# Reworking the S1 key layout so one Vector instruction covers both heads, and rehousing the LoRA weights, diagonals and inverse tiles

A Trainium2 kernel in Tile, reviewed for correctness before it was run.

## The reference

~~~python
import jax, jax.numpy as jnp
from jax import lax
import numpy as np
D_MODEL = 2048
BATCH = 1
SEQ = 256
DEPTH = 2
N_A_LAYERS = DEPTH // 2
N_B_LAYERS = DEPTH - N_A_LAYERS
RWKV_HEAD_DIM = 64
RWKV_HEADS = D_MODEL // RWKV_HEAD_DIM
DECAY_LORA = max(32, int(round(1.8 * D_MODEL ** 0.5 / 32)) * 32)
AAA_LORA = max(32, int(round(1.8 * D_MODEL ** 0.5 / 32)) * 32)
GATE_LORA = max(32, int(round(0.6 * D_MODEL ** 0.8 / 32)) * 32)
N_MIX = 6
GN_EPS = 64e-5
L2_EPS = 1e-12
HEAD_DIM = 64
N_Q_HEADS = D_MODEL // HEAD_DIM
N_KV_HEADS = max(1, N_Q_HEADS // 8)
Q_PER_KV = N_Q_HEADS // N_KV_HEADS
WINDOW = 128
BLOCK = 128
ROPE_THETA = 10000.0
D_FF = 4 * D_MODEL
RMS_EPS = 1e-6
kernel_name = "yoco_rwkv7_swa_sink_hybrid"
def rms_norm(x, gain):
    xf = x.astype(jnp.float32)
    y = xf * lax.rsqrt(jnp.mean(xf * xf, axis=-1, keepdims=True) + RMS_EPS)
    return (y * gain.astype(jnp.float32)).astype(x.dtype)
def rope(x, pos):
    half = x.shape[-1] // 2
    inv_freq = jnp.power(ROPE_THETA, -jnp.arange(half, dtype=jnp.float32) / half)
    ang = pos.astype(jnp.float32)[:, None] * inv_freq[None, :]
    cos = jnp.cos(ang)[None, :, None, :]
    sin = jnp.sin(ang)[None, :, None, :]
    xf = x.astype(jnp.float32)
    x1, x2 = xf[..., :half], xf[..., half:]
    return jnp.concatenate([x1 * cos - x2 * sin, x2 * cos + x1 * sin], axis=-1).astype(x.dtype)
def squared_relu_mlp(xn, w_up, w_down):
    return jnp.square(jax.nn.relu(xn @ w_up)) @ w_down
def wkv7_scan(r, decay, k, v, a, b):
    bsz, _, h, n = r.shape
    def step(S, inp):
        r_t, w_t, k_t, v_t, a_t, b_t = inp
        sa = jnp.einsum('bhvk,bhk->bhv', S, a_t)
        S = S * w_t[:, :, None, :] + sa[..., None] * b_t[:, :, None, :] + v_t[..., None] * k_t[:, :, None, :]
        y_t = jnp.einsum('bhvk,bhk->bhv', S, r_t)
        return S, y_t
    xs = (jnp.moveaxis(r, 1, 0), jnp.moveaxis(decay, 1, 0), jnp.moveaxis(k, 1, 0),
          jnp.moveaxis(v, 1, 0), jnp.moveaxis(a, 1, 0), jnp.moveaxis(b, 1, 0))
    S0 = jnp.zeros((bsz, h, n, n), jnp.float32)
    _, y = lax.scan(step, S0, xs)
    return jnp.moveaxis(y, 0, 1)
def rwkv7_time_mix(xn, mix, w_rkv, w0, w1, w2, a0, a1, a2, g1, g2, k_k, k_a, r_k, ln_w, ln_b, w_out):
    bsz, t, c = xn.shape
    h, n = RWKV_HEADS, RWKV_HEAD_DIM
    f32 = jnp.float32
    xx = jnp.pad(xn[:, :-1], ((0, 0), (1, 0), (0, 0))) - xn
    lerp = lambda i: xn + xx * mix[i]
    r = lerp(0) @ w_rkv[0]
    k = lerp(1) @ w_rkv[1]
    v = lerp(2) @ w_rkv[2]
    w_log = -jax.nn.softplus(-(w0 + jnp.tanh(lerp(3) @ w1) @ w2).astype(f32)) - 0.5
    decay = jnp.exp(-jnp.exp(w_log))
    a = jax.nn.sigmoid((a0 + (lerp(4) @ a1) @ a2).astype(f32))
    g = jax.nn.sigmoid(lerp(5) @ g1) @ g2
    kk = (k * k_k).astype(f32).reshape(bsz, t, h, n)
    kk = kk / jnp.maximum(jnp.sqrt(jnp.sum(kk * kk, axis=-1, keepdims=True)), L2_EPS)
    k = k.astype(f32) * (1.0 + (a - 1.0) * k_a.astype(f32))
    rh = r.astype(f32).reshape(bsz, t, h, n)
    kh = k.reshape(bsz, t, h, n)
    vh = v.astype(f32).reshape(bsz, t, h, n)
    ah = a.reshape(bsz, t, h, n)
    y = wkv7_scan(rh, decay.reshape(bsz, t, h, n), kh, vh, -kk, kk * ah)
    mu = jnp.mean(y, axis=-1, keepdims=True)
    var = jnp.mean(jnp.square(y - mu), axis=-1, keepdims=True)
    y = (y - mu) * lax.rsqrt(var + GN_EPS)
    y = y * ln_w.astype(f32).reshape(h, n) + ln_b.astype(f32).reshape(h, n)
    y = y + jnp.sum(rh * kh * r_k.astype(f32), axis=-1, keepdims=True) * vh
    y = y.reshape(bsz, t, c).astype(xn.dtype)
    return (y * g) @ w_out
def banded_sink_attention(q, k, v, sinks):
    bsz, t, _, d = q.shape
    nb = t // BLOCK
    qb = q.reshape(bsz, nb, BLOCK, N_KV_HEADS, Q_PER_KV, d)
    kb = k.reshape(bsz, nb, BLOCK, N_KV_HEADS, d)
    vb = v.reshape(bsz, nb, BLOCK, N_KV_HEADS, d)
    padw = ((0, 0), (1, 0), (0, 0), (0, 0), (0, 0))
    k_band = jnp.concatenate([jnp.pad(kb[:, :-1], padw), kb], axis=2)
    v_band = jnp.concatenate([jnp.pad(vb[:, :-1], padw), vb], axis=2)
    s = jnp.einsum('bnqkgd,bnskd->bnkgqs', qb, k_band).astype(jnp.float32) * (d ** -0.5)
    qpos = jnp.arange(BLOCK)[:, None] + BLOCK
    kpos = jnp.arange(2 * BLOCK)[None, :]
    diff = qpos - kpos
    in_window = (diff >= 0) & (diff < WINDOW)
    not_pad = (jnp.arange(nb)[:, None, None] > 0) | (kpos[None] >= BLOCK)
    valid = in_window[None] & not_pad
    s = jnp.where(valid[None, :, None, None], s, -jnp.inf)
    sink = jnp.broadcast_to(
        sinks.astype(jnp.float32).reshape(N_KV_HEADS, Q_PER_KV)[None, None, :, :, None, None],
        s.shape[:-1] + (1,))
    p = jax.nn.softmax(jnp.concatenate([s, sink], axis=-1), axis=-1)[..., :-1]
    o = jnp.einsum('bnkgqs,bnskd->bnqkgd', p.astype(v.dtype), v_band)
    return o.reshape(bsz, t, N_Q_HEADS, d)
def swa_cross_layer(xn, k_shared, v_shared, pos, w_q, q_norm, sinks, w_o):
    bsz, t, _ = xn.shape
    q = (xn @ w_q).reshape(bsz, t, N_Q_HEADS, HEAD_DIM)
    q = rope(rms_norm(q, q_norm), pos)
    o = banded_sink_attention(q, k_shared, v_shared, sinks)
    return o.reshape(bsz, t, N_Q_HEADS * HEAD_DIM) @ w_o
def setup_inputs(seed: int = 0) -> dict:
    key = jax.random.key(seed)
    ks = list(jax.random.split(key, 40))
    f32 = jnp.float32
    nxt = lambda: ks.pop()
    nrm = lambda shape, scale: jax.random.normal(nxt(), shape, f32) * scale
    D, nA, nB = D_MODEL, N_A_LAYERS, N_B_LAYERS
    H, N = RWKV_HEADS, RWKV_HEAD_DIM
    return {
        "x": nrm((BATCH, SEQ, D), 1.0),
        "a_norm": 1.0 + nrm((nA, D), 0.02),
        "a_mix": jax.random.uniform(nxt(), (nA, N_MIX, D), f32),
        "a_w_rkv": nrm((nA, 3, D, D), D ** -0.5),
        "a_w0": jax.random.uniform(nxt(), (nA, D), f32, -6.0, 0.0),
        "a_w1": nrm((nA, D, DECAY_LORA), D ** -0.5),
        "a_w2": nrm((nA, DECAY_LORA, D), 0.1 * DECAY_LORA ** -0.5),
        "a_a0": nrm((nA, D), 0.5),
        "a_a1": nrm((nA, D, AAA_LORA), D ** -0.5),
        "a_a2": nrm((nA, AAA_LORA, D), 0.1 * AAA_LORA ** -0.5),
        "a_g1": nrm((nA, D, GATE_LORA), D ** -0.5),
        "a_g2": nrm((nA, GATE_LORA, D), GATE_LORA ** -0.5),
        "a_k_k": 0.85 + nrm((nA, D), 0.05),
        "a_k_a": 1.0 + nrm((nA, D), 0.05),
        "a_r_k": nrm((nA, H, N), 0.1),
        "a_ln_x_w": 1.0 + nrm((nA, D), 0.02),
        "a_ln_x_b": nrm((nA, D), 0.02),
        "a_w_out": nrm((nA, D, D), D ** -0.5),
        "mlp_norm": 1.0 + nrm((DEPTH, D), 0.02),
        "mlp_w_up": nrm((DEPTH, D, D_FF), D ** -0.5),
        "mlp_w_down": nrm((DEPTH, D_FF, D), D_FF ** -0.5),
        "kv_norm": 1.0 + nrm((D,), 0.02),
        "w_kv": nrm((D, 2 * N_KV_HEADS * HEAD_DIM), D ** -0.5),
        "k_norm": 1.0 + nrm((HEAD_DIM,), 0.02),
        "b_norm": 1.0 + nrm((nB, D), 0.02),
        "b_w_q": nrm((nB, D, N_Q_HEADS * HEAD_DIM), D ** -0.5),
        "b_q_norm": 1.0 + nrm((nB, HEAD_DIM), 0.02),
        "b_sinks": nrm((nB, N_Q_HEADS), 0.5),
        "b_w_o": nrm((nB, N_Q_HEADS * HEAD_DIM, D), (N_Q_HEADS * HEAD_DIM) ** -0.5),
    }
def reference(x, a_norm, a_mix, a_w_rkv, a_w0, a_w1, a_w2, a_a0, a_a1, a_a2, a_g1, a_g2,
              a_k_k, a_k_a, a_r_k, a_ln_x_w, a_ln_x_b, a_w_out,
              mlp_norm, mlp_w_up, mlp_w_down,
              kv_norm, w_kv, k_norm,
              b_norm, b_w_q, b_q_norm, b_sinks, b_w_o):
    bsz, t, _ = x.shape
    pos = jnp.arange(t, dtype=jnp.int32)
    h = x
    k_shared = None
    v_shared = None
    for layer in range(DEPTH):
        if layer < N_A_LAYERS:
            i = layer
            h = h + rwkv7_time_mix(rms_norm(h, a_norm[i]), a_mix[i], a_w_rkv[i], a_w0[i], a_w1[i], a_w2[i],
                                   a_a0[i], a_a1[i], a_a2[i], a_g1[i], a_g2[i], a_k_k[i], a_k_a[i],
                                   a_r_k[i], a_ln_x_w[i], a_ln_x_b[i], a_w_out[i])
        else:
            if layer == N_A_LAYERS:
                kv = rms_norm(h, kv_norm) @ w_kv
                k_s, v_s = jnp.split(kv, 2, axis=-1)
                k_shared = rope(rms_norm(k_s.reshape(bsz, t, N_KV_HEADS, HEAD_DIM), k_norm), pos)
                v_shared = v_s.reshape(bsz, t, N_KV_HEADS, HEAD_DIM)
            j = layer - N_A_LAYERS
            h = h + swa_cross_layer(rms_norm(h, b_norm[j]), k_shared, v_shared, pos,
                                    b_w_q[j], b_q_norm[j], b_sinks[j], b_w_o[j])
        h = h + squared_relu_mlp(rms_norm(h, mlp_norm[layer]), mlp_w_up[layer], mlp_w_down[layer])
    return h
_drawn_inputs = setup_inputs
def setup_inputs(seed=0):
    import zlib
    import numpy as np
    out = dict(_drawn_inputs(seed))
    spreads = {}
    factors = {'a_norm': 2.826,
     'a_w1': 8.0,
     'a_w2': 8.0,
     'a_k_k': 2.78,
     'a_ln_x_w': 5.281,
     'a_ln_x_b': 5.145,
     'kv_norm': 8.0,
     'k_norm': 8.0,
     'b_norm': 8.0,
     'b_q_norm': 8.0,
     'b_sinks': 64.0}
    for name, (base, spread) in spreads.items():
        noise = np.random.default_rng([zlib.crc32(name.encode()), seed]).standard_normal(out[name].shape)
        drawn = base * np.exp(spread * noise) if base else spread * noise
        out[name] = __import__('jax').numpy.asarray(drawn.astype(out[name].dtype))
    for name, factor in factors.items():
        out[name] = (out[name] * factor).astype(out[name].dtype)
    return out
~~~

## The kernel before

This version passed the check below.

Parts that the change does not touch are left out, as marked.

~~~python
import math
from collections import deque
from itertools import chain
from contextlib import ExitStack
import numpy as np
import concourse.bass as bass
import concourse.tile as tile
from concourse import mybir
F32 = mybir.dt.float32
F32R = mybir.dt.float32r
AF = mybir.ActivationFunctionType
ALU = mybir.AluOpType
AX = mybir.AxisListType
P = 128
T = 256
D = 2048
KT = D // P
NPAIR = 16
NCH = 4
FF = 8192
RMS_EPS = 1e-6
GN_EPS = 64e-5
EM = math.exp(-0.5)
NXA, NXB = 32, 16
F1 = (5.0, 0.7, 3.0, 2.5, 3.0)
FM = 1.4
FS = 1.3
SIDE = 0.6
LW = 17.0
LP = 4.5
M0 = 17
SUB = 12
PH, PR = 6, (5, 8)
PG = 4
PB = dict(acc=2, ps=2, mg=2, y=1, gn=1)
WB = dict(rv=3, bt=2, st=2, sv=2, ta=2, sq=2, ei=2, nr=2, mk=1)
VECS = ["a_norm", "mix0", "mix1", "mix2", "mix3", "mix4", "mix5", "w0", "a0", "k_k", "k_a", "r_k",
        "ln_w", "ln_b", "mlp_norm0", "kv_norm", "b_norm", "mlp_norm1"]
VI = {n: i for i, n in enumerate(VECS)}
def _consts():
    c = {}
    p = np.arange(P)
# ... lines 43 to 49 left out
    c["off16"] = (s // 32 == t // 32) & (s // 16 < t // 16)
    sm = np.ones((P, NCH, 65))
    sm[:, :, 0] = 0
    c["scan"] = sm.reshape(P, -1)
    return _pack(c)
def _consts2():
# ... lines 56 to 64 left out
    ang = np.arange(T, dtype=np.float32)[:, None] * inv[None, :]
    for nm, f in (("cos", np.cos), ("sin", np.sin)):
        v = f(ang.astype(np.float64)).astype(np.float32).reshape(2, P, half).transpose(1, 0, 2)
        c[nm] = v.reshape(P, 64)
    return _pack(c)
def _pack(c):
    at, parts, off = {}, [], 0
    for k, v in c.items():
        v = np.asarray(v, np.float32)
        at[k] = (off, v.shape[1])
        off += v.shape[1]
        parts.append(v)
    return np.ascontiguousarray(np.concatenate(parts, axis=1)), at
CST, CAT = _consts()
CST2, CAT2 = _consts2()
S1W = 7 * T + 4
def s1_views(x):
    def c3(a, w=64):
        return x[:, a:a + NCH * w].rearrange("p (c t) -> p c t", c=NCH)
    bk = x[:, 2 * T:4 * T].rearrange("p (c a t) -> p c a t", c=NCH, a=2)
    return c3(0), c3(T), bk, x[:, 4 * T:5 * T], c3(5 * T, 65), c3(6 * T + 4)
class K:
    def __init__(self, tc, d, out, stop=None, dbg=None):
        self.tc, self.nc, self.d, self.out, self.stop, self.dbg = tc, tc.nc, d, out, stop, dbg or {}
    def c(self, name):
        o, w = CAT[name]
        return self.cst[:, o:o + w]
# ... lines 92 to 97 left out
    def xlt(self, name, dt=F32R, tag="xa"):
        shape = [P, 2, T] if dt == F32R else [P, 512]
        return self.xl.tile(shape, dt, tag=tag, bufs=NXA if tag == "xa" else NXB, name=name)
    def t2(self, tag, name):
        return self.wk.tile([P, 512], F32, tag=tag, bufs=WB[tag], name=name)
    def ps(self, name, tag="ps"):
        return self.pp.tile([P, 512], F32, tag=tag, bufs=PB[tag], name=name)
    def acc(self, name):
        self.nacc += 1
        return self.ps(name, self.acc_tags[self.nacc % len(self.acc_tags)])
    def split(self, raw, q, name):
        return self.high_low(raw[q // 2][:, (q % 2) * 512:(q % 2 + 1) * 512], name)
    def high_low(self, src, name):
        nc = self.nc
        k, n = src.shape
        wh = self.wsp.tile([P, 512], F32R, tag="wh", name=f"wh_{name}")[:k, :n]
        wl = self.wsp.tile([P, 512], F32R, tag="wl", name=f"wl_{name}")[:k, :n]
# ... lines 115 to 117 left out
    def load(self, src, name):
        raws = []
        for a in range(0, src.shape[1], 1024):
            b = min(a + 1024, src.shape[1])
            raw = self.wraw.tile([P, 1024], F32, tag="raw", name=f"raw_{name}_{a}")
            self.nc.sync.dma_start(raw[:, :b - a], src[:, a:b])
            raws.append(raw)
        return raws
    def gemm_c(self, src, xt, name):
        nc = self.nc
        raw = self.load(src.rearrange("p k c -> p (k c)"), name)
        ps = self.acc(f"ps_{name}")
        for q in range(4):
            wh, wl = self.split(raw, q, f"{name}_{q}")
            with self.tc.manual_schedule(engines={mybir.EngineType.PE}):
                for j in range(4):
# ... lines 134 to 164 left out
    def rsqrt(self, v, n, name):
        y = self.sm.tile([P, n], F32, tag=f"ry{n}", bufs=2, name=f"y_{name}")
        self.nc.gpsimd.tensor_tensor(y, v, self.mhalf[:, :n], ALU.pow)
        return y
    def rstd(self, h, name, vector=False):
        nc = self.nc
        ss = self.sm.tile([P, 2, 4], F32, tag="ss", name=f"ss_{name}")
        for n in range(4):
            for t in range(2):
# ... lines 174 to 176 left out
                else:
                    junk = self.sm.tile([P, 512], mybir.dt.bfloat16, tag="junk", name=f"junk_{name}{t}{n}")
# ... lines 179 to 183 left out
        v = self.sm.tile([P, 2], F32, tag="ssv", name=f"v_{name}")
# ... lines 185 to 187 left out
    def rstd_row(self, rs, name):
        nc = self.nc
        ps = self.ps(f"rb_{name}")
        for t in range(2):
            dg = self.sm.tile([P, P], F32, tag="dg", name=f"dg_{name}{t}")
            nc.vector.tensor_scalar(dg, self.c("ident"), rs[:, t:t + 1], None, ALU.mult)
            nc.tensor.matmul(ps[:, t * P:(t + 1) * P], self.ones, dg, start=True, stop=True)
        rb = self.sm.tile([P, T], F32, tag="rb", name=f"rbs_{name}")
# ... lines 196 to 219 left out
    def run(self):
        tc, nc, d = self.tc, self.nc, self.d
        with ExitStack() as es:
            self.cp = es.enter_context(tc.tile_pool(name="cp", bufs=1))
            self.xl = es.enter_context(tc.tile_pool(name="xl", bufs=1))
            self.wraw = es.enter_context(tc.tile_pool(name="wraw", bufs=4))
            self.wsp = es.enter_context(tc.tile_pool(name="wsp", bufs=3))
            self.cst = self.cp.tile([P, CST.shape[1]], F32, name="cst")
            self.par = self.cp.tile([P, len(VECS) * KT], F32, name="par")
            self.ones = self.cp.tile([P, P], F32, name="ones")
# ... lines 230 to 233 left out
            self.mhalf = self.cp.tile([P, 8], F32, name="mhalf")
            h = None
            nc.vector.memset(self.mhalf, -0.5)
            self.pp = es.enter_context(tc.tile_pool(name="pp", bufs=1, space=bass.MemoryType.PSUM))
            self.nacc = 0
            for stop, accs, part in (("rwkv", ("acc",), self.rwkv_in_order),
# ... lines 240 to 243 left out
                with tc.tile_pool(name=f"sm{stop}", bufs=1) as self.sm:
# ... lines 245 to 276 left out
    def drain(self, gen):
        for _ in gen:
            pass
    def product(self, src, xt, name, done, bank="acc"):
        nc = self.nc
        src = src.rearrange("p k c -> p (k c)")
        ps = self.ps(f"ps_{name}", bank)
        for q in range(4):
            if q % 2 == 0:
                raw = self.load(src[:, 512 * q:512 * q + 1024], f"{name}_{q}")
            wh, wl = self.split(raw, q % 2, f"{name}_{q}")
            for j in range(4):
                kt = 4 * q + j
                nc.tensor.matmul(ps, wh[:, j * P:(j + 1) * P], xt[kt].rearrange("p a t -> p (a t)"),
                                 start=(kt == 0), stop=False, skip_group_check=True)
                nc.tensor.matmul(ps[:, :T], wl[:, j * P:(j + 1) * P], xt[kt][:, 0, :],
                                 start=False, stop=(kt == KT - 1), skip_group_check=True)
                if kt == KT - 1:
                    done(ps)
                yield 0.32
    def rwkv(self):
        tc, nc, d = self.tc, self.nc, self.d
        with ExitStack() as es:
            wk = es.enter_context(tc.tile_pool(name="wk", bufs=1))
            dr = es.enter_context(tc.tile_pool(name="dr", bufs=1, space=bass.MemoryType.DRAM))
            self.wk = wk
            self.queue, self.due, self.ob = deque(), 0.0, {}
            self.side, self.sdue = deque(), 0.0
            self.sp = [dr.tile([2, P, S1W - T], F32, name=f"sp{c}") for c in range(NPAIR // 2)]
            self.za = [dr.tile([64, 32, 64], F32, name=f"za{i}") for i in range(2)]
            self.zx = [dr.tile([4, 32, 32, 64], F32, name=f"zx{i}") for i in range(2)]
            hv = self.cp.tile([P, 4 * KT], F32, name="hv")
# ... lines 309 to 316 left out
            self.bones = self.cp.tile([P, P], F32R, name="bones")
            nc.vector.tensor_copy(self.bones, self.c("bones"))
            x = self.load_h0
            rs = self.rstd(x, "x", True)
            gm = self.cp.tile([P, 2 * KT], F32, name="gm")
            nc.vector.tensor_tensor(gm[:, KT:], pv("a_norm"), pv("mix1"), ALU.mult)
            nc.vector.tensor_tensor(gm[:, :KT], pv("a_norm"), gm[:, KT:], ALU.subtract)
            dgs = []
            for t in range(2):
                dgs.append(self.sm.tile([P, P], F32, tag="dgx", bufs=2, name=f"dgx{t}"))
                nc.vector.tensor_scalar(dgs[t], self.c("ident"), rs[:, t:t + 1], None, ALU.mult)
            xn = [None] * KT
            xps = [None] * (KT // 2)
            def transposes(g):
                xps[g] = ps = self.ps(f"xT{g}", ("ps", "ps", "y", "gn")[g % 4])
                for jj in range(2):
                    kt = 2 * g + jj
                    for t in range(2):
                        nc.tensor.matmul(ps[:, jj * T + t * P:jj * T + (t + 1) * P],
                                         x[t][kt // 4][:, (kt % 4) * P:(kt % 4 + 1) * P], dgs[t], start=True, stop=True)
            for g in range(4):
                transposes(g)
            def lerp(i, kt, dst):
                nc.vector.scalar_tensor_tensor(dst, xn[kt][:, T:], self.vec(f"mix{i}", kt), xn[kt][:, :T],
                                               ALU.mult, ALU.add)
            def lerp_pool(i, kt, dst):
                nc.scalar.activation(dst, xn[kt][:, T:], AF.Copy, scale=self.vec(f"mix{i}", kt))
                nc.gpsimd.tensor_tensor(dst, dst, xn[kt][:, :T], ALU.add)
            def lerp_hl(i, nm, kt, f):
                lf = wk.tile([P, T], F32, tag="lf", bufs=3, name=f"lf{nm}{kt}")
                f(i, kt, lf)
                o = self.xlt(f"l{nm}{kt}")
                nc.scalar.activation(o[:, 0, :], lf, AF.Copy)
                nc.vector.tensor_tensor(o[:, 1, :], lf, o[:, 0, :].bitcast(F32), ALU.subtract)
                return o
            def key_done(s):
                ks = self.t2("rv", f"k_{s}").rearrange("p (j t) -> p j t", j=2)
                return ks, [lambda ps, j=j: self.join(ks[:, j], ps, f"k{2 * s + j}") for j in range(2)]
            xk = [None] * KT
            kss = {}
            first = []
            for s in range(2):
                kss[s], done = key_done(s)
                for j in range(2):
                    first.append(self.product(d["wrkv"][1, 2 * s + j], xk, f"k{2 * s + j}", done[j], ("acc", "mg")[s]))
            def lora1(i, wname, m, nm, bank, lf_, tags, lfs=None):
                per = 1024 // m // 4 * 4
                groups = [(a, min(a + P, m)) for a in range(0, m, P)]
                ps = self.ps(f"ps_{nm}", bank)
                pss = [ps[:, T * j:T * j + T] for j in range(len(groups))]
                lfs = {} if lfs is None else lfs
                for kt in range(KT):
                    if kt % per == 0:
                        raw = self.load(d[wname][:, kt:kt + per, :].rearrange("p k c -> p (k c)"), f"{nm}{kt}")[0]
                    for k in range(kt, min(kt + 4, KT)):
                        if k not in lfs:
                            lfs[k] = self.t2(tags[k % len(tags)], f"lf{nm}{k}")[:, :T]
                            lf_(i, k, lfs[k])
                    lf = lfs[kt]
                    o = (kt % per) * m
                    for (a, b), ps in zip(groups, pss):
                        nc.tensor.matmul(ps[:b - a], raw[:, o + a:o + b], lf, start=(kt == 0 and a == 0),
                                         stop=(kt == KT - 1), skip_group_check=True)
                    if kt == KT - 1:
                        lora_out[nm] = pss
                    yield 0.43 * len(groups)
            lora_out = {}
            self.hwa = [wk.tile([96, 2, T], F32R, name=f"hwa{i}") for i in range(2)]
            loras = (lora1(3, "w1", 96, "w1", "ps", lerp_pool, ("st", "bt")),
                     lora1(4, "a1", 96, "a1", "ps", lerp, ("sv", "mk")))
            def lora_block(n):
                for _ in range(n):
                    for gen in loras:
                        next(gen)
            def first_lerp(i, kt, dst):
                src = xps[kt // 2][:, (kt % 2) * T:(kt % 2 + 1) * T]
# ... lines 393 to 395 left out
            for q in range(4):
                for kt in range(4 * q, 4 * q + 4):
# ... lines 398 to 400 left out
                    nc.scalar.activation(xn[kt][:, :T], src, AF.Copy, scale=self.vec("a_norm", kt))
                    nc.gpsimd.tensor_tensor(xn[kt][:, T + 1:], xn[kt][:, :T - 1], xn[kt][:, 1:T], ALU.subtract)
                    nc.gpsimd.tensor_scalar(xn[kt][:, T:T + 1], xn[kt][:, 0:1], -1.0, None, ALU.mult)
                if q < 2:
                    transposes(2 * q + 4)
                    transposes(2 * q + 5)
                if q == 3:
                    lora_block(8)
                for gen in first:
                    for j in range(4):
                        next(gen)
            for gen in first:
                self.drain(gen)
            lora_block(8)
            for gen in loras:
                self.drain(gen)
            hwa = self.pair2("sv", "hwa")[:96]
            nc.scalar.activation(hwa[:, 0], lora_out["w1"][0][:96], AF.Tanh)
            nc.scalar.activation(hwa[:, 1], lora_out["a1"][0][:96], AF.Copy)
            nc.scalar.activation(self.hwa[0], hwa, AF.Copy)
            nc.vector.tensor_tensor(self.hwa[1], hwa, self.hwa[0].bitcast(F32), ALU.subtract)
            lfg, gt = {}, {}
            def lerp_g(kt):
                if kt % 2 == 0:
                    gt[kt // 2] = self.xlt(f"lg{kt // 2}", F32)
                lfg[kt] = gt[kt // 2][:, kt % 2 * T:kt % 2 * T + T]
                lerp_pool(5, kt, lfg[kt])
            def g_lora():
                yield from lora1(5, "g1", 256, "g1", "acc", None, (), lfg)
                sg = self.pair2("rv", "sg")
                for j, gp in enumerate(lora_out["g1"]):
                    nc.scalar.activation(sg[:, j, :], gp, AF.Tanh, scale=0.5)
                nc.vector.tensor_scalar(sg, sg, 0.5, 0.5, ALU.mult, ALU.add)
                self.sg = [wk.tile([P, 2, T], F32R, name=f"sg{i}") for i in range(2)]
# ... lines 435 to 442 left out
            gl = g_lora()
            zero = self.t2("ei", "zero")
            tc.keep_in_program_order(nc.gpsimd.memset(zero, 0.0))
            for z in self.zx:
                for q in range(4):
                    nc.sync.dma_start(z.rearrange("b r q t -> (b r q t)").rearrange("(a p t) -> a p t", a=4, p=P)[q], zero)
            xr, xv = [None] * KT, [None] * KT
            rvs = {}
            def rv_product(p, i):
                if p not in rvs:
                    rvs[p] = self.t2("rv", f"rv{p}")
                dst = rvs[p][:, :T] if i == 0 else rvs[p][:, T:]
                nm = ("r", "v")[i // 2]
                yield from self.product(d["wrkv"][i, p], (xr, xv)[i // 2], f"{nm}{p}",
                                        lambda ps: self.join(dst, ps, f"{nm}{p}"))
            side = self.key_low(0)
            ats = {}
# ... lines 460 to 463 left out
            for s in range(8):
                if s < 6:
                    kss[s + 2], done = key_done(s + 2)
                    for j in range(2):
                        self.queue.append(self.product(d["wrkv"][1, 2 * s + 4 + j], xk, f"k{2 * s + 4 + j}", done[j]))
                else:
                    self.queue.append(rv_product(s - 6, 0))
                    self.queue.append(take(gl, (8, 9)[s - 6]))
                if s == 0:
                    for kt in range(KT):
                        self.side.append(lambda kt=kt: xr.__setitem__(kt, lerp_hl(0, "r", kt, lerp)))
                if s == 6:
                    for kt in range(KT):
                        self.side.append(lambda kt=kt: lerp_g(kt))
                    for kt in range(4):
                        self.side.popleft()()
                    for kt in range(KT):
                        self.side.append(lambda kt=kt: xv.__setitem__(kt, lerp_hl(2, "v", kt, lerp_pool)))
                ks = kss.pop(s)
                side2 = self.key_norm(2 * s, ks, side)
# ... lines 484 to 597 left out
            return h
    def out_part(self, w, n, zs, out, bank):
        nc, d = self.nc, self.d
        pss = [self.ps(f"ps_wo{n}_{t}", bank) for t in range(2)]
# ... lines 602 to 618 left out
    def join(self, dst, ps, name):
        nc = self.nc
        lo = self.wk.tile([P, T], F32, tag="lo", bufs=1, name=f"lo_{name}")
# ... lines 622 to 625 left out
    def key_low(self, p):
        nc, d, wk = self.nc, self.d, self.wk
        J = range(2)
        pd = wk.tile([P, 2, NCH, 65], F32, tag="pd", bufs=1, name=f"pd{p}")
        nc.gpsimd.memset(pd[:, :, :, 0:1], 0.0)
        ta = self.pair2("ta", f"ta{p}")
        raw = self.wraw.tile([P, 1024], F32, tag="raw", name=f"raw_wa{p}")[:96, :512]
        nc.sync.dma_start(raw.rearrange("k (q x) -> k q x", q=2), d["wa2"][p:p + 2].rearrange("q k a c -> k q (a c)"))
        w = self.high_low(raw, f"wa{p}")
        for j in J:
            q = p + j
            ps = self.ps(f"wa{q}")
            for a in range(2):
                o = (2 * j + a) * P
                self.three(ps[:, a * T:a * T + T], [x[:, o:o + P] for x in w], [x[:, a] for x in self.hwa], True, True)
            nc.scalar.activation(pd[:, j, :, 1:], self.c4(ps[:, :T]), AF.Tanh, bias=self.hv[:, q:q + 1], scale=0.5)
            nc.scalar.activation(ta[:, j], ps[:, T:], AF.Tanh, bias=self.hv[:, 16 + q:17 + q], scale=0.5)
        nc.vector.tensor_scalar(pd[:, :, :, 1:], pd[:, :, :, 1:], 1.0, None, ALU.add)
        for j in J:
            x = pd[:, j].rearrange("p c t -> p (c t)")
            nc.vector.tensor_tensor_scan(x, self.c("scan"), x, 0.0, ALU.mult, ALU.add)
        return pd, ta
    def c4(self, x):
        return x.rearrange("p (c t) -> p c t", c=NCH)
    def key_norm(self, p, k, side):
        nc = self.nc
        J = range(2)
        pd, ta = side
        sq = self.pair2("sq", f"sq{p}")
        for j in J:
            nc.scalar.activation(sq[:, j], k[:, j], AF.Square, scale=self.vec("k_k", p + j))
        self.fill(FS)
        pn = self.ps(f"ss{p}", "y")
        for t in range(2):
            for j in J:
                o = (t * 2 + j) * 2
                nc.tensor.matmul(pn[:, o:o + 2], sq[:, j, t * P:(t + 1) * P], self.c("hsel"), start=True, stop=True)
        v8 = self.sm.tile([P, 8], F32, tag="v8", bufs=2, name=f"v8_{p}")
        nc.vector.tensor_scalar(v8, pn[:, :8], 1e-24, None, ALU.max)
        rn = self.rsqrt(v8, 8, f"kn{p}")
        R = self.t2("nr", f"R{p}").rearrange("p (a h e) -> p a h e", a=4, h=2)
        nc.scalar.activation(R.rearrange("p a h e -> p (a h) e"), rn.unsqueeze(2).broadcast_to([P, 8, 64]), AF.Copy,
                             scale=-1.0)
        S1 = [self.wk.tile([P, S1W], F32, tag="S1", bufs=2, name=f"S1_{p + j}") for j in J]
        V = [s1_views(x) for x in S1]
        for j in J:
            nc.scalar.activation(V[j][4], pd[:, j], AF.Exp, scale=-0.5 * EM)
        Ei = self.pair2("ei", f"ei{p}")
        nc.scalar.activation(Ei.rearrange("p j (c t) -> p j c t", c=NCH), pd[:, :, :, 1:], AF.Exp, scale=0.5 * EM)
        for j in J:
            kp = V[j][3]
            nc.gpsimd.tensor_scalar(kp, ta[:, j], self.hv[:, 32 + p + j:33 + p + j],
                                    self.hv[:, 48 + p + j:49 + p + j], ALU.mult, ALU.add)
            nc.gpsimd.tensor_tensor(kp, k[:, j], kp, ALU.mult)
            for h, sl in enumerate((slice(0, 64), slice(64, 128))):
                nc.gpsimd.tensor_tensor(V[j][2][sl, :, 1 - h, :], self.c4(kp)[sl], self.c4(Ei[:, j])[sl], ALU.mult)
        return R, S1, V, ta, Ei, sq
    def key_mid(self, p, k, side):
        nc = self.nc
        J = range(2)
        R, S1, V, ta, Ei, sq = side
        pb = self.ps(f"nb{p}", "gn").rearrange("p (j t) -> p j t", j=2)
        for t in range(2):
            for j in J:
                nc.tensor.transpose(pb[:, j, t * P:(t + 1) * P], R[:, t * 2 + j].rearrange("p h e -> p (h e)"),
                                    self.c("ident"))
        kk, u = sq, ta
        for j in J:
            nc.vector.scalar_tensor_tensor(kk[:, j], k[:, j], self.vec("k_k", p + j), pb[:, j], ALU.mult, ALU.mult)
        nc.vector.scalar_tensor_tensor(u, ta, 1.0, kk, ALU.add, ALU.mult)
        for j in J:
            _, A, BK, kp, E, _ = V[j]
            nc.gpsimd.tensor_tensor(A, self.c4(kk[:, j]), E[:, :, 0:64], ALU.mult)
            for h, sl in enumerate((slice(0, 64), slice(64, 128))):
                nc.vector.scalar_tensor_tensor(BK[sl, :, h, :], self.c4(u[:, j])[sl], -0.5, self.c4(Ei[:, j])[sl],
                                               ALU.mult, ALU.mult)
            nc.sync.dma_start(self.sp[p // 2][j, :, :S1W - 2 * T], S1[j][:, T:S1W - T])
        return V
    def key_high(self, p, V, ats):
        nc, wk = self.nc, self.wk
        H = [slice(0, 64), slice(64, 128)]
        for j in range(2):
            q = p + j
            _, A, BK, _, _, _ = V[j]
            ps = self.ps(f"at{q}", ("y", "gn")[j]).rearrange("p (c t) -> p c t", t=64)[:, :NCH]
            for c in range(NCH):
                for h in range(2):
                    nc.tensor.matmul(ps[H[h], c, :], BK[H[h], c, h, :], A[H[h], c, :], start=True, stop=True)
            AT = wk.tile([P, NCH, 64], F32, tag="t1", bufs=10, name=f"AT{q}")
            nc.vector.tensor_tensor(AT, ps, self.c("strict").unsqueeze(1).broadcast_to([P, NCH, 64]), ALU.mult)
            za = self.za[(q // 4) % 2]
            for h in range(2):
                a = h * 16 + (q % 4) * 4
                with self.tc.high_priority():
                    nc.sync.dma_start(za[:, a:a + 4, :], AT[H[h]])
            ats[q] = AT
    def substitute(self, g):
        nc = self.nc
        za, zx = self.za[g % 2], self.zx[g % 2]
        sub = [slice(16 * b, 16 * b + 16) for b in range(4)]
        blk = [slice(32 * b, 32 * b + 32) for b in range(4)]
        iv = [self.t2("ei", f"iv0{g}"), self.t2("nr", f"iv1{g}")]
        At, pr, Vf, Uf = [x[:, a:a + T] for x in iv for a in (0, T)]
        At, U, V = [x.rearrange("p (s t) -> p s t", s=16) for x in (At, Uf, Vf)]
        for b in range(4):
            nc.sync.dma_start(At[blk[b]], za[sub[b], :, sub[b]].rearrange("s q t -> q s t"))
        nc.gpsimd.memset(Uf, 0.0)
        nc.gpsimd.memset(Uf[:, 0:256:17], 1.0)
        for t in range(1, 16):
            yield
# ... lines 736 to 740 left out
        for b in range(4):
            nc.sync.dma_start(zx[b, :, :, sub[b]].rearrange("r q t -> q r t"),
                              iv[1][blk[b]].rearrange("p (r t) -> p r t", t=16))
    def merges(self, c, ats):
        nc = self.nc
        H = [slice(0, 64), slice(64, 128)]
        lo, hi = [[slice(64 * h + a, 64 * h + a + 32) for h in range(2)] for a in (0, 32)]
        A, B = slice(0, 32), slice(32, 64)
        full = slice(0, 64)
        g, i0 = c // 2, c % 2 * 2
        def two(tag, nm):
            x = self.t2(tag, f"{nm}{c}")
            return x, x.rearrange("p (i c t) -> p i c t", i=2, c=NCH)
        tx, ty = ("st", "bt") if c < 5 else ("sq", "nr")
        X, XT = two(tx, "X"), two(ty, "XT")
        for a, x in enumerate((X, XT)):
            z = self.zx[g % 2][:, 16 * a:16 * a + 16].rearrange("b s (h j) t -> h b s (j t)", h=2)
            for h in range(2):
                with self.tc.high_priority():
                    nc.sync.dma_start(x[0][H[h]], z[h, :, :, 256 * i0:256 * i0 + 512])
        off = two("mk", "mk")[1]
        at = [ats[2 * c + i] for i in range(2)]
        for i in range(2):
            nc.gpsimd.tensor_tensor(off[:, i], ats[2 * c + i],
                                    self.c("off16").unsqueeze(1).broadcast_to([P, NCH, 64]), ALU.mult)
        def mm(nm, po, k, L, m, R, n):
            ps = self.ps(f"{nm}{c}", "mg").rearrange("p (i c t) -> p i c t", i=2, c=NCH)
            for i in range(2):
                for j in range(NCH):
                    for h in range(2):
                        nc.tensor.matmul(ps[po[h], i, j, n], L[i][k[h], j, m], R[k[h], i, j, n], start=True, stop=True)
            return ps
        def each(x):
            return [x[:, i] for i in range(2)]
        X = X[1]
        Q, Qv = two("sv", "Q")
        nc.scalar.activation(Qv, mm("p16_", H, H, each(off), full, X, full), AF.Copy)
        yield 1.3
# ... lines 779 to 784 left out
        ps = mm("p32_", hi, lo, at, B, X, A)
        Qv = two("sv", "Q32")[1]
        for h in range(2):
            nc.scalar.activation(Qv[hi[h], :, :, A], ps[hi[h], :, :, A], AF.Copy)
# ... lines 789 to 791 left out
        nc.vector.tensor_copy(XT[1][lo[1], :, :, B], ps[lo[1], :, :, B])
        nc.sync.dma_start(self.sp[c][:, :, S1W - 2 * T:].rearrange("i p t -> p i t"),
                          XT[0].rearrange("p (i t) -> p i t", i=2))
        yield 0.7
    def prep_load(self, p):
        S1 = self.wk.tile([P, S1W], F32, tag="S1", bufs=2, name=f"S1b_{p}")
        self.nc.sync.dma_start(S1[:, T:], self.sp[p // 2][p % 2])
        return {"S1": S1}
    def prep(self, p, rv, st):
        nc, wk = self.nc, self.wk
        S1 = st["S1"]
        R, A, BK, kp, E, XT = s1_views(S1)
        RA = S1[:, :2 * T].rearrange("p (a c t) -> p c a t", a=2, c=NCH)
        H = [slice(0, 64), slice(64, 128)]
        r, v = rv[:, :T], rv[:, T:]
        nc.vector.tensor_tensor(R, self.c4(r), E[:, :, 1:], ALU.mult)
        SC = [[None] * NCH for _ in range(2)]
        msc = self.c("msc")
        pss = [self.ps(f"sc{p}{h}").rearrange("p (c t) -> p c t", c=NCH) for h in range(2)]
        for c in range(NCH):
            for h in range(2):
                nc.tensor.matmul(pss[h][:, c, :], BK[H[h], c].rearrange("p a t -> p (a t)"), RA[H[h], c],
                                 start=True, stop=True)
        for a in (0, 2):
            for h in range(2):
                x = wk.tile([P, 2, P], F32, tag="t1", bufs=10, name=f"SC{p}{h}{a}")
                nc.vector.tensor_tensor(x, pss[h][:, a:a + 2], msc.unsqueeze(1).broadcast_to([P, 2, P]), ALU.mult)
                nc.gpsimd.tensor_copy(x[H[h], :, 64:], A[H[h], a:a + 2])
                SC[h][a], SC[h][a + 1] = x[:, 0], x[:, 1]
        yield 1.75
        kr = [H[1], H[0]]
        idh = [self.c("ident")[x, x] for x in H]
        ST = self.t2("st", f"ST{p}").rearrange("p (c h t) -> p c h t", c=NCH, h=2)
        SV = self.t2("sv", f"SV{p}").rearrange("p (c h t) -> p c h t", c=NCH, h=2)
        BT = self.t2("bt", f"BT{p}").rearrange("p (h c t) -> p h c t", c=NCH, h=2)
        pss = [self.ps(f"bt{p}{h}").rearrange("p (c t) -> p c t", t=64) for h in range(2)]
        for c in range(NCH):
            for h in range(2):
                nc.tensor.transpose(pss[h][:, c, :], BK[H[h], c].rearrange("p a t -> p (a t)"), idh[h])
            nc.tensor.transpose(pss[0][:, 4 + c, :], rv[H[0], T - 64 + 64 * c:T + 64 + 64 * c], idh[0])
            nc.tensor.transpose(pss[1][:64, 4 + c, :], v[H[1], 64 * c:64 * c + 64], idh[1])
        for h in range(2):
            nc.scalar.activation(ST[kr[h], :, h, :], pss[h][kr[h], 4:8, :], AF.Copy)
            nc.scalar.activation(BT[:, h], pss[h][:, :4, :], AF.Copy)
            nc.gpsimd.tensor_copy(SV[kr[h], :, h, :], ST[kr[h], :, h, :])
        st.update(R=R, E=E, XT=XT, SC=SC, ST=ST, SV=SV, BT=BT)
        yield 0.9
    def bonus(self, p, rv, st):
        nc = self.nc
        r, v = rv[:, :T], rv[:, T:]
        ob = self.t2("ei", f"ob{p}")
        self.ob[p] = ob
        bv = ob[:, T:]
        nc.vector.scalar_tensor_tensor(bv, r, self.vec("r_k", p), s1_views(st["S1"])[3], ALU.mult, ALU.mult)
        bps = self.ps(f"bon{p}")
        bh = self.wk.tile([P, 2, T], F32R, tag="nr", bufs=WB["nr"], name=f"bh{p}")
        nc.gpsimd.tensor_copy(bh[:, 0], bv)
        nc.vector.tensor_tensor(bh[:, 1], bv, bh[:, 0].bitcast(F32), ALU.subtract)
        for i in range(2):
# ... lines 851 to 853 left out
    def chain(self, p, st, hop):
        nc, wk = self.nc, self.wk
        H = [slice(0, 64), slice(64, 128)]
        kr = [H[1], H[0]]
        R, E, XT, SC, ST, SV, BT = (st[n] for n in ("R", "E", "XT", "SC", "ST", "SV", "BT"))
        yps = self.ps(f"y{p}", "y")
        for c in range(NCH):
            first = c == 0
            g = self.ps(f"g{p}{c}", "mg")
            for h in range(2):
                if first:
                    nc.tensor.matmul(g[H[h], :64], SC[h][c][kr[h], 64:], SV[kr[h], c, h, :], start=True, stop=True)
                else:
                    nc.tensor.matmul(g[H[h], :64], SC[h][c][:, 64:], SV[:, c, h, :], start=True, stop=True)
            G = wk.tile([P, 64], F32, tag="G", bufs=2, name=f"G{p}{c}")
            nc.vector.tensor_copy(G, g[:, :64])
            ys = [yps[H[h], c * 64:(c + 1) * 64] for h in range(2)]
            if not first:
                for h in range(2):
                    nc.tensor.matmul(ys[h], R[H[h], c, :], SV[H[h], c, h, :], start=True, stop=False)
            hop()
            sap = self.ps(f"sa{p}{c}", "mg")
# ... lines 876 to 880 left out
            if c < NCH - 1:
# ... lines 882 to 891 left out
                if c < NCH - 2:
                    Se = wk.tile([P, 64], F32, tag="Se", bufs=2, name=f"Se{p}{c}")
# ... lines 894 to 900 left out
    def post(self, p, yps, ob):
        nc, wk = self.nc, self.wk
        y3 = self.c4(yps[:, :T])
        mu = wk.tile([P, NCH], F32, tag="mu", name=f"mu{p}")
# ... lines 905 to 910 left out
        var = wk.tile([P, NCH], F32, tag="var", name=f"var{p}")
# ... lines 912 to 916 left out
    def post_pe(self, p, post, zs):
# ... lines 918 to 922 left out
        H = [slice(0, 64), slice(64, 128)]
# ... lines 924 to 940 left out
    def mlp(self, h, layer, xtag, htag):
        tc, nc, d = self.tc, self.nc, self.d
        with ExitStack() as es:
            mp = es.enter_context(tc.tile_pool(name=f"mlp{layer}", bufs=3))
            xt = self.xt0[0] if layer == 0 else self.xT(h, ["mlp_norm1"], "m1", [(xtag, xtag)])[0]
            rb = self.rstd_row(self.rstd(h, f"m{layer}"), f"m{layer}")
            for c in range(4):
                hid = []
                for f in range(16):
                    ff = 16 * c + f
                    ps = self.gemm_c(d["up"][layer, ff], xt, f"u{layer}_{ff}")
                    u = mp.tile([P, T], F32, tag="u", name=f"u{layer}_{ff}")
                    w = mp.tile([P, T], F32, tag="w", name=f"w{layer}_{ff}")
# ... lines 954 to 966 left out
    def attention(self, h):
        tc, nc, d = self.tc, self.nc, self.d
        with ExitStack() as es:
            ap = es.enter_context(tc.tile_pool(name="ap", bufs=1))
            a2 = es.enter_context(tc.tile_pool(name="a2", bufs=2))
            self.cst2 = ap.tile([P, CST2.shape[1]], F32, name="cst2")
            nc.scalar.dma_start(self.cst2, d["cst2"])
            self.rowv = ap.tile([P, 160], F32, name="rowv")
# ... lines 975 to 978 left out
            for nm, o in (("k", 0), ("q", 64)):
                g = self.rowv[:, o:o + 64]
                for t in range(2):
                    cs = self.c2("cos")[:, t * 32:(t + 1) * 32]
                    sn = self.c2("sin")[:, t * 32:(t + 1) * 32]
                    tb = ap.tile([P, 2, 64], F32, name=f"tab_{nm}{t}")
# ... lines 985 to 989 left out
            def norm_rope(src, nh, t, nm, dst, name):
                sq = a2.tile([P, 512], F32, tag="sq", name=f"sq_{name}")[:, :nh * 64]
                s3 = src.rearrange("p (h e) -> p h e", e=64)
                nc.scalar.activation(sq, src, AF.Square)
                v = self.sm.tile([P, nh], F32, tag=f"qv{nh}", bufs=2, name=f"qv_{name}")
# ... lines 995 to 1006 left out
            vs = [ap.tile([P, T], F32, name=f"v_{t}") for t in range(2)]
            kT = [ap.tile([P, T], F32, name=f"kT_{g}") for g in range(4)]
            def kv_evac(t, ps):
                kv = a2.tile([P, 512], F32, tag="q", name=f"k_{t}")
# ... lines 1011 to 1013 left out
                kd = a2.tile([P, 4, 2, 64], F32, tag="qr", name=f"kd_{t}")
# ... lines 1015 to 1023 left out
            def project(n):
                qT = a2.tile([P, 4, T], F32, tag="qT", bufs=3, name=f"qT{n}")
                def q_evac(t, ps):
                    q = a2.tile([P, 512], F32, tag="q", name=f"q{n}{t}")
                    with tc.high_priority():
                        nc.scalar.activation(q, ps, AF.Copy, scale=rs[:, t:t + 1])
                    qr = a2.tile([P, 512], F32, tag="qr", name=f"qr{n}{t}")
# ... lines 1031 to 1072 left out
    def softmax(self, a2, qT, kT, a, bank):
        nc = self.nc
        sl = (slice(0, P), slice(P, 384))
        mx, ng, den, es = (self.sm.tile([P, 2, 2], F32, tag=n, bufs=2, name=f"{n}{a}")
# ... lines 1077 to 1080 left out
        for i in range(2):
# ... lines 1082 to 1085 left out
            s = a2.tile([P, 384], F32, tag="s", bufs=4, name=f"s{a + i}")
# ... lines 1087 to 1100 left out
        for i in range(2):
# ... lines 1102 to 1106 left out
            r = a2.tile([P, 384], F32, tag="pt", bufs=4, name=f"pts{a + i}")
# ... lines 1108 to 1140 left out
def build(arrays, stop=None):
    import concourse.bacc as bacc
    nc = bacc.Bacc("TRN2", target_bir_lowering=False, num_devices=1)
    d = {n: nc.dram_tensor(f"in_{n}", list(a.shape), F32, kind="ExternalInput").ap() for n, a in arrays.items()}
    out = nc.dram_tensor("out_0", (T, D), F32, kind="ExternalOutput").ap()
# ... lines 1146 to 1155 left out
~~~

## The change

The BK part of S1 is staggered into nine 64-column blocks, so that the b columns of both heads of a pair sit at the same offsets and one Vector instruction writes them, while `bk_both` still gives each head a contiguous 128-column operand. The w1 and a1 LoRA weights are loaded whole into the S1 slots, which are idle at that point, so they no longer compete for the weight-streaming buffers. The `dgx` diagonals move into the `sq` tag, `iv1` gets a tag of its own, and the r lerps start two steps later to balance the engines.

~~~diff
--- before.py
+++ after.py
@@ -32,9 +32,9 @@
 SUB = 12
 PH, PR = 6, (5, 8)
 PG = 4
 PB = dict(acc=2, ps=2, mg=2, y=1, gn=1)
-WB = dict(rv=3, bt=2, st=2, sv=2, ta=2, sq=2, ei=2, nr=2, mk=1)
+WB = dict(rv=3, bt=2, st=2, sv=2, ta=2, sq=2, ei=2, nr=2, mk=1, iv=1)
 VECS = ["a_norm", "mix0", "mix1", "mix2", "mix3", "mix4", "mix5", "w0", "a0", "k_k", "k_a", "r_k",
         "ln_w", "ln_b", "mlp_norm0", "kv_norm", "b_norm", "mlp_norm1"]
 VI = {n: i for i, n in enumerate(VECS)}
 def _consts():
@@ -76,14 +76,23 @@
         parts.append(v)
     return np.ascontiguousarray(np.concatenate(parts, axis=1)), at
 CST, CAT = _consts()
 CST2, CAT2 = _consts2()
-S1W = 7 * T + 4
+S1W = 7 * T + 68
+BKW = 9 * 64
 def s1_views(x):
     def c3(a, w=64):
         return x[:, a:a + NCH * w].rearrange("p (c t) -> p c t", c=NCH)
-    bk = x[:, 2 * T:4 * T].rearrange("p (c a t) -> p c a t", c=NCH, a=2)
-    return c3(0), c3(T), bk, x[:, 4 * T:5 * T], c3(5 * T, 65), c3(6 * T + 4)
+    o = 2 * T + BKW
+    return c3(0), c3(T), x[:, 2 * T:o], x[:, o:o + T], c3(o + T, 65), c3(o + 2 * T + 4)
+def bk_b(bk):
+    return bk[:, 64:].rearrange("p (c a t) -> p c a t", c=NCH, a=2)[:, :, 0, :]
+def bk_k(bk, h):
+    sl = slice(64 * h, 64 * h + 64)
+    return bk[sl, 64 * (1 - h):64 * (9 - h)].rearrange("p (c a t) -> p c a t", c=NCH, a=2)[:, :, 1 - h, :]
+def bk_both(bk, h, c):
+    a = 64 * (2 * c + 1 - h)
+    return bk[64 * h:64 * h + 64, a:a + 128]
 class K:
     def __init__(self, tc, d, out, stop=None, dbg=None):
         self.tc, self.nc, self.d, self.out, self.stop, self.dbg = tc, tc.nc, d, out, stop, dbg or {}
     def c(self, name):
@@ -320,11 +329,11 @@
             rs = self.rstd(x, "x", True)
             gm = self.cp.tile([P, 2 * KT], F32, name="gm")
             nc.vector.tensor_tensor(gm[:, KT:], pv("a_norm"), pv("mix1"), ALU.mult)
             nc.vector.tensor_tensor(gm[:, :KT], pv("a_norm"), gm[:, KT:], ALU.subtract)
-            dgs = []
+            dgx, dgs = self.t2("sq", "dgx"), []
             for t in range(2):
-                dgs.append(self.sm.tile([P, P], F32, tag="dgx", bufs=2, name=f"dgx{t}"))
+                dgs.append(dgx[:, t * P:(t + 1) * P])
                 nc.vector.tensor_scalar(dgs[t], self.c("ident"), rs[:, t:t + 1], None, ALU.mult)
             xn = [None] * KT
             xps = [None] * (KT // 2)
             def transposes(g):
@@ -358,16 +367,16 @@
             for s in range(2):
                 kss[s], done = key_done(s)
                 for j in range(2):
                     first.append(self.product(d["wrkv"][1, 2 * s + j], xk, f"k{2 * s + j}", done[j], ("acc", "mg")[s]))
-            def lora1(i, wname, m, nm, bank, lf_, tags, lfs=None):
-                per = 1024 // m // 4 * 4
+            def lora1(i, wname, m, nm, bank, lf_, tags, lfs=None, raw=None):
+                per = KT if raw else 1024 // m // 4 * 4
                 groups = [(a, min(a + P, m)) for a in range(0, m, P)]
                 ps = self.ps(f"ps_{nm}", bank)
                 pss = [ps[:, T * j:T * j + T] for j in range(len(groups))]
                 lfs = {} if lfs is None else lfs
                 for kt in range(KT):
-                    if kt % per == 0:
+                    if kt % per == 0 and per < KT:
                         raw = self.load(d[wname][:, kt:kt + per, :].rearrange("p k c -> p (k c)"), f"{nm}{kt}")[0]
                     for k in range(kt, min(kt + 4, KT)):
                         if k not in lfs:
                             lfs[k] = self.t2(tags[k % len(tags)], f"lf{nm}{k}")[:, :T]
@@ -381,10 +390,11 @@
                         lora_out[nm] = pss
                     yield 0.43 * len(groups)
             lora_out = {}
             self.hwa = [wk.tile([96, 2, T], F32R, name=f"hwa{i}") for i in range(2)]
-            loras = (lora1(3, "w1", 96, "w1", "ps", lerp_pool, ("st", "bt")),
-                     lora1(4, "a1", 96, "a1", "ps", lerp, ("sv", "mk")))
+            low = [wk.tile([P, S1W], F32, tag="S1", bufs=2, name=f"low_{n}")[:, :KT * 96] for n in ("w1", "a1")]
+            loras = (lora1(3, "w1", 96, "w1", "ps", lerp_pool, ("st", "bt"), raw=low[0]),
+                     lora1(4, "a1", 96, "a1", "ps", lerp, ("sv", "mk"), raw=low[1]))
             def lora_block(n):
                 for _ in range(n):
                     for gen in loras:
                         next(gen)
@@ -404,15 +414,18 @@
                 if q < 2:
                     transposes(2 * q + 4)
                     transposes(2 * q + 5)
                 if q == 3:
-                    lora_block(8)
+                    lora_block(4)
                 for gen in first:
                     for j in range(4):
                         next(gen)
+                if q == 0:
+                    for w, n in zip(low, ("w1", "a1")):
+                        nc.sync.dma_start(w, d[n].rearrange("p k c -> p (k c)"))
             for gen in first:
                 self.drain(gen)
-            lora_block(8)
+            lora_block(12)
             for gen in loras:
                 self.drain(gen)
             hwa = self.pair2("sv", "hwa")[:96]
             nc.scalar.activation(hwa[:, 0], lora_out["w1"][0][:96], AF.Tanh)
@@ -468,9 +481,9 @@
                         self.queue.append(self.product(d["wrkv"][1, 2 * s + 4 + j], xk, f"k{2 * s + 4 + j}", done[j]))
                 else:
                     self.queue.append(rv_product(s - 6, 0))
                     self.queue.append(take(gl, (8, 9)[s - 6]))
-                if s == 0:
+                if s == 2:
                     for kt in range(KT):
                         self.side.append(lambda kt=kt: xr.__setitem__(kt, lerp_hl(0, "r", kt, lerp)))
                 if s == 6:
                     for kt in range(KT):
@@ -677,9 +690,9 @@
             nc.gpsimd.tensor_scalar(kp, ta[:, j], self.hv[:, 32 + p + j:33 + p + j],
                                     self.hv[:, 48 + p + j:49 + p + j], ALU.mult, ALU.add)
             nc.gpsimd.tensor_tensor(kp, k[:, j], kp, ALU.mult)
             for h, sl in enumerate((slice(0, 64), slice(64, 128))):
-                nc.gpsimd.tensor_tensor(V[j][2][sl, :, 1 - h, :], self.c4(kp)[sl], self.c4(Ei[:, j])[sl], ALU.mult)
+                nc.gpsimd.tensor_tensor(bk_k(V[j][2], h), self.c4(kp)[sl], self.c4(Ei[:, j])[sl], ALU.mult)
         return R, S1, V, ta, Ei, sq
     def key_mid(self, p, k, side):
         nc = self.nc
         J = range(2)
@@ -695,11 +708,9 @@
         nc.vector.scalar_tensor_tensor(u, ta, 1.0, kk, ALU.add, ALU.mult)
         for j in J:
             _, A, BK, kp, E, _ = V[j]
             nc.gpsimd.tensor_tensor(A, self.c4(kk[:, j]), E[:, :, 0:64], ALU.mult)
-            for h, sl in enumerate((slice(0, 64), slice(64, 128))):
-                nc.vector.scalar_tensor_tensor(BK[sl, :, h, :], self.c4(u[:, j])[sl], -0.5, self.c4(Ei[:, j])[sl],
-                                               ALU.mult, ALU.mult)
+            nc.vector.scalar_tensor_tensor(bk_b(BK), self.c4(u[:, j]), -0.5, self.c4(Ei[:, j]), ALU.mult, ALU.mult)
             nc.sync.dma_start(self.sp[p // 2][j, :, :S1W - 2 * T], S1[j][:, T:S1W - T])
         return V
     def key_high(self, p, V, ats):
         nc, wk = self.nc, self.wk
@@ -709,9 +720,9 @@
             _, A, BK, _, _, _ = V[j]
             ps = self.ps(f"at{q}", ("y", "gn")[j]).rearrange("p (c t) -> p c t", t=64)[:, :NCH]
             for c in range(NCH):
                 for h in range(2):
-                    nc.tensor.matmul(ps[H[h], c, :], BK[H[h], c, h, :], A[H[h], c, :], start=True, stop=True)
+                    nc.tensor.matmul(ps[H[h], c, :], bk_b(BK)[H[h], c, :], A[H[h], c, :], start=True, stop=True)
             AT = wk.tile([P, NCH, 64], F32, tag="t1", bufs=10, name=f"AT{q}")
             nc.vector.tensor_tensor(AT, ps, self.c("strict").unsqueeze(1).broadcast_to([P, NCH, 64]), ALU.mult)
             za = self.za[(q // 4) % 2]
             for h in range(2):
@@ -723,9 +734,9 @@
         nc = self.nc
         za, zx = self.za[g % 2], self.zx[g % 2]
         sub = [slice(16 * b, 16 * b + 16) for b in range(4)]
         blk = [slice(32 * b, 32 * b + 32) for b in range(4)]
-        iv = [self.t2("ei", f"iv0{g}"), self.t2("nr", f"iv1{g}")]
+        iv = [self.t2("ei", f"iv0{g}"), self.t2("iv", f"iv1{g}")]
         At, pr, Vf, Uf = [x[:, a:a + T] for x in iv for a in (0, T)]
         At, U, V = [x.rearrange("p (s t) -> p s t", s=16) for x in (At, Uf, Vf)]
         for b in range(4):
             nc.sync.dma_start(At[blk[b]], za[sub[b], :, sub[b]].rearrange("s q t -> q s t"))
@@ -809,9 +820,9 @@
         msc = self.c("msc")
         pss = [self.ps(f"sc{p}{h}").rearrange("p (c t) -> p c t", c=NCH) for h in range(2)]
         for c in range(NCH):
             for h in range(2):
-                nc.tensor.matmul(pss[h][:, c, :], BK[H[h], c].rearrange("p a t -> p (a t)"), RA[H[h], c],
+                nc.tensor.matmul(pss[h][:, c, :], bk_both(BK, h, c), RA[H[h], c],
                                  start=True, stop=True)
         for a in (0, 2):
             for h in range(2):
                 x = wk.tile([P, 2, P], F32, tag="t1", bufs=10, name=f"SC{p}{h}{a}")
@@ -826,9 +837,9 @@
         BT = self.t2("bt", f"BT{p}").rearrange("p (h c t) -> p h c t", c=NCH, h=2)
         pss = [self.ps(f"bt{p}{h}").rearrange("p (c t) -> p c t", t=64) for h in range(2)]
         for c in range(NCH):
             for h in range(2):
-                nc.tensor.transpose(pss[h][:, c, :], BK[H[h], c].rearrange("p a t -> p (a t)"), idh[h])
+                nc.tensor.transpose(pss[h][:, c, :], bk_both(BK, h, c), idh[h])
             nc.tensor.transpose(pss[0][:, 4 + c, :], rv[H[0], T - 64 + 64 * c:T + 64 + 64 * c], idh[0])
             nc.tensor.transpose(pss[1][:64, 4 + c, :], v[H[1], 64 * c:64 * c + 64], idh[1])
         for h in range(2):
             nc.scalar.activation(ST[kr[h], :, h, :], pss[h][kr[h], 4:8, :], AF.Copy)
~~~

## The check

The check is the build for the chip, then a run in the instruction-level simulator with its race detector on. The run must end, and the outputs must be finite and agree with the reference within bounds. The ways it can end:

A. it passes
B. a data race: two accesses to the same memory (SBUF, PSUM or DRAM) that nothing orders, a PSUM bank conflict among them
C. a semaphore race: a wait that different increments can meet, or an increment or clear that is not ordered with a wait and can change what the wait sees
D. deadlock or hang: instructions wait on each other for ever, whether the build finds the cycle, the simulator stops, or the run times out
E. NaN or inf turns up in an output or on the way
F. wrong values: finite, but they differ from the reference by more than the check allows
G. a read of memory that was never written or still holds another tile's data, or an access out of bounds
H. the build refuses the kernel: no space, an operand or instruction that the hardware rules do not allow, or a check of the builder such as low-precision accumulation
I. the chip stops the program with an error

## The review, before the run

**S1 offsets.** With T=256, `BKW`=576 and `o`=1088, the views are R 0–256, A 256–512, BK 512–1088, kp 1088–1344, E 1344–1604 and XT 1604–1860. This equals `S1W`=1860. The spill writes `S1W - 2*T`=1348 columns from 256–1604, `merges` writes the last 256, and `prep_load` reads 1604. All widths agree.

**Staggered blocks.** `bk_b` is blocks 1, 3, 5, 7 on all partitions. `bk_k` is blocks 2, 4, 6, 8 for h=0 and 0, 2, 4, 6 for h=1. `bk_both` gives (2c+1, 2c+2), which is b,k, for h=0 and (2c, 2c+1), which is k,b, for h=1. This matches the old order in `a`, so the score matmuls, the transposes and `msc` see the same operands. The merged Vector instruction has all operands starting at partition 0.

**Written bytes against read bytes: the least trusted place.** Nine blocks exist, but each half of the partitions writes only eight. Nobody writes block 0 on partitions 0–63 (columns 512–576), nor block 8 on partitions 64–127 (columns 1024–1088). `key_norm` and `key_mid` are shown whole, and neither contains a memset for these corners. No compute instruction reads them.

The spill does read them: `nc.sync.dma_start(self.sp[p // 2][j, :, :S1W - 2 * T], S1[j][:, T:S1W - T])` covers columns 256–1604 on all 128 partitions. Before the change every byte of that range was written: A, both halves of BK, kp, and E including its 65th column.

What do the corners hold? The S1 tag has two slots, and the first tiles in them are now `low_w1` and `low_a1`, whose DMA fills columns 0–1536. Both corners lie inside that range. When `S1_0` and `S1_1` take the slots, the corners still hold bytes of the `low` tiles, and the first spill reads 64×64 words of them twice per tile. Without `low`, those bytes would be never-written memory. The simulator refuses such a read, although the values would never reach a result. Tile orders the slot's reuse behind the last reads of `low`, so this is stale data rather than a race.

**LoRA weights.** `low` is 1536 of 1860 columns. Its DMA comes after the products of q=0 and before the first `lora_block` at q=3. With `per`=16 the offset `(kt % per) * m` is right and the reload is skipped. `g1` still has `raw=None` and reloads every four. The steps are 4+12=16, as 8+8 were.

**Slot order on S1.** Both `low` tiles are last read before `key_norm` first writes an S1 tile, so two slots suffice and no cycle appears.

**`dgx` in `sq`.** One tile holds both 128-column halves. It is last read by the transposes at q=1, before `key_norm` needs `sq`.

**`iv` with one slot.** `iv1` of group g is last read by the `zx` DMAs that end `substitute(g)`. This is safe if groups run one after another; the driving code is not shown. `nr` only loses a user.

**r lerps at s=2.** They must be done by s=6, where `rv_product` reads `xr` and four `popleft` calls expect `lerp_g`. Four steps remain for 16 items at `SIDE`=0.6, about 9.6 units. The fill amounts in `F1` sum to 14.2, so one step is probably enough.

**Space.** The change adds 2 KiB for `iv` and 512 bytes for S1, and drops 1 KiB for `dgx`, a net 1.5 KiB per partition. The Trainium skill's SBUF page leaves about 208 KiB usable. The visible tiles come close to that, so a refusal is possible but not shown.

**PSUM and numerics.** Banks, tags and start flags are unchanged. The arithmetic is the same per element.

Chances: A 8%, B 2%, C 1%, D 3%, E 3%, F 2%, G 75%, H 5%, I 1%.

Forecast: G.

## The result

The version read memory that it had not written, or went out of bounds.

~~~text
RuntimeError: Attempt to read data for sbuf tensor S1_0_778 (id: 180) accessed memory that's potentially conflicting with
  - low_w1_175 (line 394, 
~~~

## The repair

A later version passed the same check. Against the failing version:

~~~diff
--- before.py
+++ after.py
@@ -681,18 +681,19 @@
                              scale=-1.0)
         S1 = [self.wk.tile([P, S1W], F32, tag="S1", bufs=2, name=f"S1_{p + j}") for j in J]
         V = [s1_views(x) for x in S1]
         for j in J:
             nc.scalar.activation(V[j][4], pd[:, j], AF.Exp, scale=-0.5 * EM)
         Ei = self.pair2("ei", f"ei{p}")
         nc.scalar.activation(Ei.rearrange("p j (c t) -> p j c t", c=NCH), pd[:, :, :, 1:], AF.Exp, scale=0.5 * EM)
         for j in J:
             kp = V[j][3]
+            nc.gpsimd.memset(V[j][2].rearrange("p (s t) -> p s t", t=64)[:, 0:9:8, :], 0.0)
             nc.gpsimd.tensor_scalar(kp, ta[:, j], self.hv[:, 32 + p + j:33 + p + j],
                                     self.hv[:, 48 + p + j:49 + p + j], ALU.mult, ALU.add)
             nc.gpsimd.tensor_tensor(kp, k[:, j], kp, ALU.mult)
             for h, sl in enumerate((slice(0, 64), slice(64, 128))):
                 nc.gpsimd.tensor_tensor(bk_k(V[j][2], h), self.c4(kp)[sl], self.c4(Ei[:, j])[sl], ALU.mult)
         return R, S1, V, ta, Ei, sq
     def key_mid(self, p, k, side):
         nc = self.nc
         J = range(2)
~~~

## Why

The cause is the staggered layout of `BKW = 9 * 64` together with a spill that still copies the whole range. `bk_b` writes blocks 1, 3, 5 and 7 on all 128 partitions. `bk_k` writes blocks 2, 4, 6 and 8 on partitions 0–63 for h=0, and blocks 0, 2, 4 and 6 on partitions 64–127 for h=1. Each half therefore fills eight of nine blocks. Block 0 on partitions 0–63 (columns 512–576) and block 8 on partitions 64–127 (columns 1024–1088) are left with no writer.

No visible compute instruction takes those corners of an S1 tile as an operand. `bk_both` reads blocks 2c+1 and 2c+2 for h=0, and 2c and 2c+1 for h=1, so it stays inside the written eight.

The spill in `key_mid` does touch them: `nc.sync.dma_start(self.sp[p // 2][j, :, :S1W - 2 * T], S1[j][:, T:S1W - T])`. With `S1W`=1860 and T=256 it reads columns 256–1604 on every partition. In the old layout BK was 4·2·64 columns and both heads filled all of it, so the same line read only written bytes.

The order of events is as follows.

1. The line `low = [wk.tile([P, S1W], F32, tag="S1", bufs=2, ...` makes the first two tiles of the S1 tag. Counting down from the hunk header `@@ -381,10 +390,11 @@` puts it at line 394, which is the line in the message.
2. Their DMA fills columns 0–1536, since `KT * 96` is 1536. Both corners lie inside.
3. After the LoRA generators have drained, `S1_0` takes the slot of `low_w1`. It writes E, kp, BK and A, but not the corners.
4. The spill of `S1_0` reads columns 256–1604. The corners still belong to the earlier tile, and the simulator reports that reading `S1_0_778` conflicts with `low_w1_175`.

The message as printed breaks off and does not name the reading instruction. The spill is identified by the code: it is the only visible read of `S1_0` that goes outside what was written.

The repair adds one line in `key_norm`: `nc.gpsimd.memset(V[j][2].rearrange("p (s t) -> p s t", t=64)[:, 0:9:8, :], 0.0)`. The slice 0:9:8 selects blocks 0 and 8, on all partitions. It stands before the `bk_k` writes, which then overwrite block 8 on partitions 0–63 and block 0 on partitions 64–127. After it every byte of columns 256–1604 has been written by the S1 tile itself before the spill.

This is a cure of the read, not a way around the check: the spilled corners become zeros of the current tile. It should change no result, because no visible compute instruction takes the corners as operands. A spill cut into pieces that skip the corners would also remove the stale read here, but then the reload would need the same cuts (not run).

The repaired version passed with nothing else changed in the diff. The `iv` tag, the `dgx` move, the later r lerps, the LoRA load and the larger `S1W` are therefore not separate faults under this check. The `low` tiles decide what the corners hold at the first spill. Without them that spill would meet never-written memory instead (not run).

## On a chip

Nothing shown says that a chip would object. By the code, the spill would carry leftover words to `sp` and `prep_load` would bring them back into corners that no visible instruction reads, so the results should not change; this has not been run on a chip.

## The review in hindsight

The review was right. The deciding step was to list the written blocks per partition half, "Nine blocks exist, but each half of the partitions writes only eight", and then to hold that list against the DMA's range of 256–1604 rather than against the compute operands alone. It also predicted which tile would be in the way by noting that `low` fills columns 0–1536 of the same slots.

Two places stayed weak. Space was left at "a refusal is possible but not shown" without a printed sum of the tiles; the repaired version builds, so that worry was empty. The r lerps were closed with "probably enough", an estimate rather than a count. Neither affected the forecast.

## What to carry to other kernels

When a layout is padded or staggered, list the written blocks for each partition range and compare them with every whole-range copy of the tile, such as a spill to DRAM, not only with the compute operands. A bulk DMA reads the gaps even when no result depends on them. Putting another tile into the same tag changes what a gap holds, and the simulator refuses such a DMA's read of bytes that still belong to that earlier tile. Clear the gaps before the partial writes that overlap them.
